# A change to a kernel

A Trainium2 kernel in raw Bass. Each change is traced through the code before it is run; then its result is given, and at the end why.

## The inputs

From the reference program:

~~~python
D_MODEL = 2048
BATCH = 1
SEQ = 512
DEPTH = 1
CHUNK = 64
Q_BLOCK = 128
ROPE_THETA = 10000.0
EPS = 1e-6
MIX_WIDTH = D_MODEL
HEAD_DIM = 128
A_WIDTH = MIX_WIDTH // 2
B_WIDTH = MIX_WIDTH - A_WIDTH
A_HEADS = A_WIDTH // HEAD_DIM
B_HEADS = B_WIDTH // HEAD_DIM
IDX_HEADS = 16
IDX_DIM = 64
TOPK_MAX = 256
SPLITS = (A_WIDTH, A_WIDTH, A_WIDTH, A_WIDTH, IDX_HEADS * IDX_DIM, IDX_DIM, IDX_HEADS,
          B_WIDTH, B_WIDTH, B_WIDTH, B_WIDTH)
N_IN = sum(SPLITS)
DEPTH_2 = 2
SB_HEADS = 8
SB_HEAD_DIM = 128
SB_WIDTH = SB_HEADS * SB_HEAD_DIM
POOL_WINDOWS = (2, 4, 8, 16)
POOL_GROUPS = len(POOL_WINDOWS)
POOL_WIDTH = D_MODEL - SB_WIDTH
POOL_GROUP_DIM = POOL_WIDTH // POOL_GROUPS
MIX_WIDTH_2 = SB_WIDTH + POOL_WIDTH
EVEN_IN = 4 * SB_WIDTH + 2 * POOL_WIDTH
BLOCK_Q = 128
RWKV_HEAD_DIM = 64
RWKV_HEADS = D_MODEL // RWKV_HEAD_DIM
DECAY_LORA = 96
ICLR_LORA = 96
GN_EPS = 64e-5
L2_EPS = 1e-12
LN_EPS = 1e-5
DEEPNORM_ALPHA = (2 * DEPTH_2) ** 0.25
def setup_inputs(seed=0):
    out = dict(first_inputs(seed))
    for name, value in second_inputs(seed + 1).items():
        if name != "x":
            out[name + "_2"] = value
    return out
def setup_inputs(seed=0):
    import zlib
    import numpy as np
    out = dict(_drawn_inputs(seed))
    spreads = {}
    factors = {'ada_b': 4.129,
     'norm_g': 8.0,
     'q_norm_g': 8.0,
     'k_norm_g': 8.0,
     'idx_k_norm_g': 8.0,
     'hgrn_lb_logits': 8.0,
     'hgrn_norm_g': 8.0,
     'ev_pool_scale_2': 4.14,
     'od_w1_2': 8.0,
     'od_w2_2': 8.0,
     'od_a0_2': 8.0,
     'od_k_k_2': 36.091,
     'od_k_a_2': 6.318,
     'od_gn_w_2': 6.85,
     'od_gn_b_2': 25.707}
    for name, (base, spread) in spreads.items():
        noise = np.random.default_rng([zlib.crc32(name.encode()), seed]).standard_normal(out[name].shape)
        drawn = base * np.exp(spread * noise) if base else spread * noise
        out[name] = jnp.asarray(drawn.astype(out[name].dtype))
    for name, factor in factors.items():
        out[name] = (out[name] * factor).astype(out[name].dtype)
    return out
~~~

## The kernel

This version passes the check below. Parts that the changes do not touch are left out, as marked.

~~~python
import math
from contextlib import ExitStack
import numpy as np
import concourse.bass as bass
from concourse import mybir
F32 = mybir.dt.float32
F32R = mybir.dt.float32r
I32 = mybir.dt.int32
ACT = mybir.ActivationFunctionType
ALU = mybir.AluOpType
AX = mybir.AxisListType
P = 128
SEQ = 512
# ... lines 14 to 19 stand in the diff
HEADS = 8
HD = 128
IDX_HEADS, IDX_DIM, N_SEL = 16, 64, 128
CH = 64
# ... lines 24 to 29 left out
IDX_SCALE = IDX_DIM ** -0.5
# ... lines 31 to 34 left out
G_KW = 0
G_QI = 1
G_ATT = G_QI + 2
G_HG = G_ATT + HEADS
G_OUT1 = G_HG + HEADS
G_EVA = G_OUT1 + 4
# ... lines 41 to 47 stand in the diff
_at = 0
for _name, _n in (("c", 16), ("ada_b", 48), ("norm_g", 16), ("qg", 1), ("kg", 1), ("ikg", 1), ("lb0", 8),
                  ("lb1", 8), ("hg", 1), ("pscale", 8), ("mu", 96), ("w0", 16), ("a0", 16), ("k_k", 16),
                  ("k_a", 16), ("r_k", 16), ("gn_w", 16), ("gn_b", 16), ("ln_g", 32), ("ln_b", 32), ("freq", 2)):
    COLS[_name] = _at
    _at += _n
NCOLS = _at
# ... lines 55 to 67 left out
COL_O = [sum(COL_W[:b]) for b in range(TB)]
CAUSAL = sum(ROW_W)
def wait(eng, sem, value):
    if not isinstance(value, int) or value > 0:
# ... lines 72 to 78 stand in the diff
            return ctx.enter_context(nc.sbuf_tensor(name, shape, dt))
        def sem(name):
            return ctx.enter_context(nc.semaphore(name))
        x1_d = nc.dram_tensor("x1_scratch", (KT, P, SEQ), F32).ap()
        rkvg_d = nc.dram_tensor("rkvg_scratch", (4, KT, P, SEQ), F32).ap()
        at = (nc.sbuf_base + 31) // 32 * 32
        WS = sb("WS", [P, (2 * KT + 4 * SKT) * SEQ])
# ... lines 86 to 90 left out
        WH = [placed(f"WH{r}", [P, SKT, GC], (2 * KT + SKT * r) * SEQ) for r in range(2)]
        WL = [placed(f"WL{r}", [P, SKT, GC], (2 * KT + SKT * (2 + r)) * SEQ) for r in range(2)]
        X = sb("X", [P, KT * SEQ])
        RAW = [sb(f"RAW{r}", [P, SKT * GC]) for r in range(2)]
        NWK = 18
        WK = sb("WK", [P, NWK * SEQ])
        TBL = sb("TBL", [P, CAUSAL + 4 * SEQ])
        COL = sb("COL", [P, NCOLS])
        MOD = sb("MOD", [P, 48])
# ... lines 100 to 105 left out
        OMU = sb("OMU", [P, 6 * KT])
        PJ = ctx.enter_context(nc.psum_tensor("PJ", [P, 4, SEQ], F32))
        AB = ctx.enter_context(nc.psum_tensor("AB", [P, 4, SEQ], F32))
# ... lines 109 to 111 left out
        def col(name, i=0):
            return COL[:, bass.ds(COLS[name] + i, 1)]
        def wk(i, n=1):
            return WK[:, i * SEQ:(i + n) * SEQ]
# ... lines 116 to 123 left out
        consts_in = sem("consts_in")
        x_in = sem("x_in")
        ada_in = [sem(f"ada_in{r}") for r in range(4)]
        cols_in = sem("cols_in")
        ada_used = sem("ada_used")
        ada_added = sem("ada_added")
        ones_set = sem("ones_set")
        row_sum = sem("row_sum")
# ... lines 132 to 138 stand in the diff
        x_sd = sem("x_sd")
        raw_in = [sem(f"raw_in{r}") for r in range(2)]
        wh_ready = sem("wh_ready")
        wl_ready = sem("wl_ready")
        slot_done = sem("slot_done")
        evac_a = sem("evac_a")
        evac_d = sem("evac_d")
        src_ready = sem("src_ready")
        xh_ready = sem("xh_ready")
        xl_ready = sem("xl_ready")
        table_in = sem("table_in")
        band_in = sem("band_in")
        S = {}
        def s(name):
            if name not in S:
                S[name] = sem(name)
            return S[name]
# ... lines 156 to 163 left out
        def ada_pe(pe, cg, b, squares=False):
            wait(pe, row_out, cg - 1)
            for k in range(SLOTS):
                pe.wait_ge(ada_in[k], 16 * cg + 16)
                for j in range(ADA_PE):
                    at = (k * SKT + j) * SEQ
# ... lines 170 to 187 left out
        def ada_act(act, cg, b):
            act.wait_ge(row_sum, cg + 1)
            wait(act, row_used, cg - 1)
            nc.scalar.activation(ada_row(b), AB[0:1, 2 + b, :], ACT.Copy).then_inc(row_out, 1)
        def ada_dve(dve, cg, b):
            wait(dve, row_sum, cg - 1)
            for k in range(SLOTS):
# ... lines 195 to 197 left out
                w, c = WK[:, (SKT * k + ADA_PE) * SEQ:SKT * (k + 1) * SEQ], SILU[:, SKT * k + ADA_PE:SKT * (k + 1)]
                if k == 0:
                    nc.vector.tensor_scalar(ada_sum(b), w, c, None, ALU.mult).then_inc(ada_added, 1)
# ... lines 201 to 207 stand in the diff
                wait(pe, xl_ready, KT * refill + SKT * (k + 1))
            wait(pe, wl_ready, g + 1)
# ... lines 210 to 249 stand in the diff
            evac()
            if steps is not None:
# ... lines 252 to 266 stand in the diff
            evac()
            if steps is not None:
# ... lines 269 to 275 stand in the diff
            for kt in tiles:
                wait(act, src_ready, KT * e + kt + 1)
                if kt % SKT == 0:
                    wait(act, slot_done, SLOTS * (G - 1) + kt // SKT + 1)
                nc.scalar.activation(tile(XH, kt), src(kt), ACT.Copy).then_inc(xh_ready, 1)
        def dve_refill(dve, e, src, tiles=range(KT)):
            for kt in tiles:
                wait(dve, xh_ready, KT * e + kt + 1)
                nc.vector.tensor_tensor(tile(XL, kt), src(kt), tile(XH, kt).bitcast(F32),
                                        ALU.subtract).then_inc(xl_ready, 1)
        def evac_act_plain(n0, n1, scale0=1.0):
            def f():
                if scale0 != 1.0:
                    nc.scalar.activation(wk(0), PJ[:, 0, :], ACT.Copy, scale=scale0)
                    nc.scalar.activation(wk(1), PJ[:, 1, :], ACT.Copy).then_inc(evac_a, 1)
                else:
                    nc.scalar.activation(WK[:, n0 * SEQ:n1 * SEQ].rearrange("p (b n) -> p b n", n=SEQ),
                                         PJ[:, n0:n1, :], ACT.Copy).then_inc(evac_a, 1)
            return f
        def evac_dve_plain(n0, n1):
            def f():
                nc.vector.tensor_copy(WK[:, n0 * SEQ:n1 * SEQ].rearrange("p (b n) -> p b n", n=SEQ),
                                      PJ[:, n0:n1, :]).then_inc(evac_d, 1)
            return f
# ... lines 300 to 418 left out
        def kw_act_pre(act):
            nc.scalar.drain()
            nc.scalar.activation(wk(4), wk(0), ACT.Square).then_inc(ix("sq"), 1)
# ... lines 422 to 436 left out
        def qi_pe(pe, u, k):
# ... lines 438 to 445 left out
            elif k == 1:
                wait(pe, ix("roped"), u + 1)
                n = 0
                for hh in range(8):
                    lo = (hh % 2) * IDX_DIM
# ... lines 451 to 458 left out
        def qi_act(act, u, k):
            if k == 1:
                for n in range(32):
# ... lines 462 to 464 left out
                    nc.scalar.activation(wk(13 + n % 2)[:, 0:ROW_W[b]], AB[:, n % 4, 0:ROW_W[b]], ACT.Relu,
                                         scale=IDX_SCALE).then_inc(ix("relu"), 1)
# ... lines 467 to 667 left out
        def out_act(act, g, n, gate, bank):
            def f():
                wait(act, s("res_added"), g)
                for j in (2, 3):
                    scale = MOD[:, bass.ds(32 + n + j, 1)] if gate else 1.0
                    m = nc.scalar.activation(wk(14 + j), bank[:, j, :], ACT.Copy, scale=scale)
                m.then_inc(evac_a, 1)
            return f
        def out_dve(dve, g, n, kind, bank, G):
            def f():
                if kind != 3:
                    wait(dve, s("res_in"), 16 * g + 16)
                for j in range(4):
                    if j == 2:
                        wait(dve, evac_a, G + 1)
                    y = bank[:, j, :] if j < 2 else wk(14 + j)
                    x = tile(X, n + j)
                    if kind == 1:
                        if j < 2:
                            m = nc.vector.scalar_tensor_tensor(x, y, MOD[:, bass.ds(32 + n + j, 1)], wk(j), ALU.mult,
                                                               ALU.add)
                        else:
                            m = nc.vector.tensor_tensor(x, y, wk(j), ALU.add)
                    else:
                        m = nc.vector.scalar_tensor_tensor(x, x if kind == 3 else wk(j), ALPHA, y, ALU.mult, ALU.add)
                    if j == 1:
                        m.then_inc(evac_d, 1)
                if kind == 1:
                    dve.drain().then_inc(s("res_added"), 1)
                else:
                    dve.drain().then_inc(s("res_added"), 1)
                    for j in range(4):
                        nc.vector.tensor_tensor(SUM, SUM, tile(X, n + j), ALU.add)
                        dve.drain()
            return f
# ... lines 703 to 788 left out
        def sb_dve(dve, h, k):
# ... lines 790 to 792 left out
            elif k == 1:
                z, a, sp = (WK[:, i * SEQ:i * SEQ + CAUSAL] for i in (4, 7, 10))
# ... lines 795 to 827 left out
        def pool_act_pre(act, g, G):
            wait(act, evac_d, G + 1)
            wait(act, s("mix_done"), PBASE + g)
            nc.scalar.activation(wk(14, 2), wk(2, 2), ACT.Silu).then_inc(pk("gs"), 1)
        def pool_pe(pe, g, k):
            if k == 0:
                wait(pe, evac_a, G_POOL + 1 + g)
# ... lines 835 to 849 left out
            elif k == 2:
                wait(pe, pk("copied"), g + 1)
                wait(pe, pk("w_in"), 16 * g + 16)
# ... lines 853 to 856 left out
                m.then_inc(pk("mixed"), 1)
        def pool_act(act, g, k):
            if k == 0:
                wait(act, pk("u_t"), g + 1)
                nc.scalar.activation(wk(4), AB[:, 0, :], ACT.Copy).then_inc(pk("u_a"), 1)
            elif k == 1:
                wait(act, pk("pooled"), g + 1)
                nc.scalar.activation(blocks4(wk(6, 2)), AB[:, 2:4, :], ACT.Copy).then_inc(pk("copied"), 1)
        blocks4 = lambda a: a.rearrange("p (b n) -> p b n", n=SEQ)
        def pool_dve(dve, g, k):
# ... lines 867 to 869 left out
            elif k == 2:
                wait(dve, pk("mixed"), g + 1)
# ... lines 872 to 876 left out
        s("mix_scaled")
        ZERO = SC[:, 5:6]
        def mix_act(act, e, k, G):
# ... lines 880 to 897 stand in the diff
                nc.scalar.activation(blocks4(wk(0, 2)), bank[:, 0:2, :], ACT.Copy).then_inc(evac_a, 1)
            return f
        def rw_dve(dve, n, bank):
            def f():
                wait(dve, s("rk_stored"), 16 * n)
                nc.vector.tensor_copy(blocks4(wk(2, 2)), bank[:, 2:4, :]).then_inc(evac_d, 1)
            return f
        def ws(i, n=1):
            buf, first = ((WS, 0) if i < 48 else (RAW[0], 48) if i < 52 else (RAW[1], 52) if i < 56 else
# ... lines 907 to 912 left out
        bank = lambda i: PJ[:, i, :] if i < 4 else AB[:, i - 4, :]
# ... lines 914 to 1021 left out
        def products(b, lhs, rhs, done, width=P):
# ... lines 1023 to 1184 left out
        def wv_dve(dve, p, more):
# ... lines 1186 to 1209 left out
            for c in range(1, NCH - 1):
                dve.wait_ge(wv("hop"), 6 * p + c)
                STT(wc(T_S, c + 1), bank(c % 2)[:, 0:P], DEC[:, c:c + 1], wc(T_GG, c), ALU.mult,
                    ALU.add).then_inc(wv("st"), 1)
# ... lines 1214 to 1218 left out
            V(ws(T_O), ws(T_O), bank(2), ALU.subtract).then_inc(wv("oc"), 1)
# ... lines 1220 to 1226 left out
            V(tile(WK, p), ws(T_O), ws(T_GS), ALU.mult).then_inc(wv("done"), 1)
# ... lines 1228 to 1234 left out
        def _(sp):
            sp.dma_start(COL[:, :], cols_d).then_inc(cols_in, 16)
            for k in range(SLOTS):
                sp.dma_start(WK[:, k * 4 * SEQ:(k + 1) * 4 * SEQ], ada_d[0, k]).then_inc(ada_in[k], 16)
            sp.dma_start(MAT[:, :], mats_d).then_inc(consts_in, 16)
            sp.dma_start(CI[:, :], causal_i_d).then_inc(consts_in, 16)
            sp.dma_start(MASK.bitcast(I32)[:, 0:SEQ], positions).then_inc(consts_in, 16)
            for q in range(4):
                sp.dma_start(X[:, q * 4 * SEQ:(q + 1) * 4 * SEQ].rearrange("p (k n) -> p k n", n=SEQ),
                             xT.rearrange("(k p) n -> p k n", p=P)[:, q * 4:(q + 1) * 4, :]).then_inc(x_in, 16)
            with sp.Fori(1, ADA_GROUPS) as cg:
                for k in range(SLOTS):
                    sp.wait_ge(ada_used, SLOTS * (cg - 1) + (k + 1))
                    sp.wait_ge(ada_added, SLOTS * (cg - 1) + (k + 1))
# ... lines 1249 to 1264 stand in the diff
            wv_load(sp, 0)
            wv_load_lora(sp, 0)
            with sp.Fori(0, PAIRS - 1) as p:
                sp.wait_ge(wv("lora"), p + 1)
                wv_load_lora(sp, p + 1)
                sp.wait_ge(wv("free"), p + 1)
# ... lines 1271 to 1277 stand in the diff
            sp.wait_ge(s("out_stored"), 16 * KT)
        @block.gpsimd
        def _(pool):
            pool.wait_ge(ix("roped"), 2)
            pool.dma_start(RESET, rows_d[:, 0:SEQ]).then_inc(table_in, 16)
            pool.wait_ge(s("mix_done"), HEADS)
            pool.dma_start(BAND, band_d).then_inc(band_in, 16)
            pool.wait_ge(s("mix_done"), 2 * HEADS)
            for g in range(4):
                wait(pool, s("res_added"), g)
                src = xT.rearrange("(k p) n -> p k n", p=P)
                pool.dma_start(blocks4(wk(0, 4)), src[:, 4 * g:4 * g + 4, :]).then_inc(s("res_in"), 16)
                pool.wait_ge(s("res_added"), g + 1)
                pool.dma_start(x1_d[4 * g:4 * g + 4].rearrange("k p n -> p k n"),
                               blocks4(X[:, 4 * g * SEQ:4 * (g + 1) * SEQ])).then_inc(s("res_stored"), 16)
            for g in range(4):
                pool.wait_ge(s("mix_done"), PBASE if g == 0 else PBASE + g)
                pool.dma_start(WP, wpool_d[g]).then_inc(pk("w_in"), 16)
# ... lines 1296 to 1301 left out
            for n in range(16):
                m, g = n // 4, n % 4
                pool.wait_ge(evac_a, G_RW + n + 1)
                pool.wait_ge(evac_d, G_RW + n + 1)
                pool.dma_start(rkvg_d[m, 4 * g:4 * g + 4].rearrange("k p n -> p k n"),
                               blocks4(wk(0, 4))).then_inc(s("rk_stored"), 16)
            pool.wait_ge(s("rk_stored"), 256)
            pool.wait_ge(wl_ready, SLOTS * G_OUT3)
            pool.wait_ge(slot_done, SLOTS * G_OUT3)
            pool.dma_start(RSET, rows_d[:, 0:SEQ]).then_inc(s("reset_in"), 16)
# ... lines 1312 to 1316 left out
        def _(pe):
# ... lines 1318 to 1336 left out
            def pe_out(G0, refill, steps=None):
                pe_group(pe, G0, refill=refill, bank=PJ, ago=1, steps=steps)
                pe_group(pe, G0 + 1, bank=AB, ago=1)
                with pe.Fori(1, 2) as i:
                    pe_group(pe, G0 + 2 * i, bank=PJ, ago=1)
                    pe_group(pe, G0 + 2 * i + 1, bank=AB, ago=1)
# ... lines 1343 to 1349 left out
            pe_group(pe, G_POOL, steps=lambda k: sb_pe(pe, HEADS - 1, k))
            with pe.Fori(1, 4) as g:
                pe_group(pe, G_POOL + g, steps=lambda k: pool_pe(pe, g - 1, k))
            for k in range(5):
# ... lines 1354 to 1364 stand in the diff
                pe_inputs(pe, 0, i)
            for i in range(9):
                pe_matrices(pe, 0, i)
# ... lines 1368 to 1374 stand in the diff
            act.wait_ge(cols_in, 16)
            nc.scalar.activation(SILU, COL[:, COLS["c"]:COLS["c"] + KT], ACT.Silu).then_inc(silu_c, 1)
            ada_act(act, 0, 0)
            for kt in range(KT):
# ... lines 1379 to 1381 left out
                nc.scalar.activation(wk(16 + kt % 2), tile(X, kt), ACT.Square).then_inc(x_sq, 1)
# ... lines 1383 to 1385 left out
            for j, t in enumerate((COS, SIN, COSI, SINI)):
                nc.scalar.activation(t, t, ACT.Sin)
            nc.scalar.drain().then_inc(angles, 1)
# ... lines 1389 to 1404 stand in the diff
                      pre=lambda: att_act_pre(act, 0, G_ATT))
            with act.Fori(1, HEADS) as h:
                act_group(act, G_ATT + h, evac_act_plain(0, 2), steps=lambda k: att_act(act, h - 1, k),
                          pre=lambda: att_act_pre(act, h, G_ATT + h))
            act_group(act, G_HG, evac_act_plain(0, 2), steps=lambda k: att_act(act, HEADS - 1, k),
                      pre=lambda: hg_act_pre(act, 0, G_HG))
            with act.Fori(1, HEADS) as h:
                act_group(act, G_HG + h, evac_act_plain(0, 2), steps=lambda k: hg_act(act, h - 1, k),
                          pre=lambda: hg_act_pre(act, h, G_HG + h))
            for k in range(3):
                act_refill(act, 1, lambda kt: tile(X, kt), G_OUT1, range(SKT * k, SKT * (k + 1)))
                if k == 0:
# ... lines 1417 to 1426 stand in the diff
            act_group(act, G_EVA, evac_act_plain(0, 2, ATT_SCALE), pre=lambda: sb_act_pre(act, 0, G_EVA))
            with act.Fori(1, HEADS) as h:
                act_group(act, G_EVA + h, evac_act_plain(0, 2, ATT_SCALE), steps=lambda k: sb_act(act, h - 1, k),
                          pre=lambda: sb_act_pre(act, h, G_EVA + h))
            act_group(act, G_POOL, evac_act_plain(0, 2), steps=lambda k: sb_act(act, HEADS - 1, k),
                      pre=lambda: pool_act_pre(act, 0, G_POOL))
            with act.Fori(1, 4) as g:
                act_group(act, G_POOL + g, evac_act_plain(0, 2), steps=lambda k: pool_act(act, g - 1, k),
                          pre=lambda: pool_act_pre(act, g, G_POOL + g))
# ... lines 1436 to 1454 stand in the diff
            act.wait_ge(wv("zero"), 2)
            for i in range(LEVELS):
                act_inputs(act, 0, i)
            act_matrices(act, 0)
            with act.Fori(0, PAIRS - 1) as p:
                wv_act(act, p, True)
            wv_act(act, PAIRS - 1, False)
# ... lines 1462 to 1468 stand in the diff
            for j, b in enumerate((PJ, AB)):
                act_group(act, G_OUT3 + 2 + j, out_act(act, 10 + j, 8 + 4 * j, False, b), last=j == 1)
            ln_act(act, 1)
        @block.vector
        def _(dve):
# ... lines 1474 to 1480 left out
            nc.vector.tensor_scalar(OMU[:, :], COL[:, COLS["mu"]:COLS["mu"] + 6 * KT], -1.0, 1.0, ALU.mult, ALU.add)
# ... lines 1482 to 1507 left out
            for cg in range(5, 9):
                ada_dve(dve, cg, cg % 2)
                if cg == 5:
                    dve.wait_ge(x_sd, 1)
                    nc.vector.reciprocal(wk(16), wk(16))
                    dve.drain()
                for kt in range(4 * (cg - 5), 4 * (cg - 4)):
                    nc.vector.tensor_tensor(tile(X, kt), tile(X, kt), wk(16), ALU.mult)
            ada_dve(dve, 9, 1)
# ... lines 1517 to 1524 stand in the diff
            dve.drain()
            nc.vector.tensor_tensor(LB[:, :], LB[:, :], SMALL[:, 64:72], ALU.mult)
            dve.drain()
            nc.vector.tensor_scalar(OMLB[:, :], LB[:, :], -1.0, 1.0, ALU.mult, ALU.add)
            dve.wait_ge(row_used, ADA_GROUPS)
            nc.vector.tensor_tensor(MOD[:, :], AB[:, 1, 0:48], COL[:, COLS["ada_b"]:COLS["ada_b"] + 48], ALU.add)
            dve.drain()
            nc.vector.scalar_tensor_tensor(MOD[:, 16:32], MOD[:, 16:32], 1.0,
# ... lines 1533 to 1546 stand in the diff
                if k:
                    dve_split(dve, G_ATT, k + 1)
                qi_dve(dve, 1, k)
# ... lines 1550 to 1553 left out
            dve_group(dve, G_HG, evac_dve_plain(2, 4), steps=lambda k: att_dve(dve, HEADS - 1, k),
                      pre=lambda: hg_dve_pre(dve, 0))
            with dve.Fori(1, HEADS) as h:
                dve_group(dve, G_HG + h, evac_dve_plain(2, 4), steps=lambda k: hg_dve(dve, h - 1, k),
                          pre=lambda: hg_dve_pre(dve, h))
            dve.drain().then_inc(src_ready, KT - 1)
            for k in range(3):
                dve_refill(dve, 1, lambda kt: tile(X, kt), range(SKT * k, SKT * (k + 1)))
                if k == 0:
# ... lines 1563 to 1573 stand in the diff
            dve.drain().then_inc(src_ready, KT)
            dve_refill(dve, 2, lambda kt: tile(X, kt))
            dve_group(dve, G_EVA, evac_dve_plain(2, 4))
            with dve.Fori(1, HEADS) as h:
                dve_group(dve, G_EVA + h, evac_dve_plain(2, 4), steps=lambda k: sb_dve(dve, h - 1, k))
            dve_group(dve, G_POOL, evac_dve_plain(2, 4), steps=lambda k: sb_dve(dve, HEADS - 1, k))
            with dve.Fori(1, 4) as g:
                dve_group(dve, G_POOL + g, evac_dve_plain(2, 4), steps=lambda k: pool_dve(dve, g - 1, k))
            for k in range(5):
                pool_dve(dve, 3, k)
            dve.drain().then_inc(src_ready, KT)
# ... lines 1585 to 1603 stand in the diff
            dve.wait_ge(wv("zero"), 2)
            for i in range(6):
                dve_inputs(dve, 0, i)
# ... lines 1607 to 1610 left out
            with dve.Fori(0, PAIRS - 1) as p:
                wv_dve(dve, p, True)
            wv_dve(dve, PAIRS - 1, False)
            nc.vector.memset(SUM, 0.0)
# ... lines 1615 to 1621 stand in the diff
                    dve_group(dve, G, out_dve(dve, 8 + 2 * i + j, 8 * i + 4 * j, 3, b, G))
            for j, b in enumerate((PJ, AB)):
                G = G_OUT3 + 2 + j
                dve_group(dve, G, out_dve(dve, 10 + j, 8 + 4 * j, 3, b, G), last=j == 1)
            ln_dve(dve, 1)
def constants():
# ... lines 1628 to 1650 left out
        for first in range(2):
# ... lines 1652 to 1656 left out
    for j, half in enumerate((64, 32)):
        inv = (10000.0 ** (-np.arange(half, dtype=np.float32) / np.float32(half)).astype(np.float64)).astype(np.float32)
        freq[:, j] = inv[i % half]
    return mats, causal, np.ascontiguousarray(reset), band.reshape(P, -1), freq
# ... lines 1661 to 1667 stand in the diff
         od_r_k_2, od_gn_w_2, od_gn_b_2, od_w_o_2, ln_g_2, ln_b_2):
    mats, causal, reset, band, freq = constants()
    cols = np.concatenate(
        [by_channel(c), by_channel(ada_b), by_channel(norm_g), by_channel(q_norm_g), by_channel(k_norm_g),
         by_channel(np.tile(np.asarray(idx_k_norm_g).reshape(-1), 2)), by_channel(hgrn_lb_logits),
         by_channel(hgrn_norm_g), by_channel(ev_pool_scale_2),
# ... lines 1674 to 1693 stand in the diff
        for h in range(HEADS):
            put(np.concatenate([w_in[:, base + 1024 * i + P * h:base + 1024 * i + P * (h + 1)] for i in range(4)],
                               axis=1))
    for g in range(4):
        put(np.asarray(w_out)[0][:, GC * g:GC * (g + 1)])
    for h in range(HEADS):
        put(np.concatenate([ev[:, 1024 * i + P * h:1024 * i + P * (h + 1)] for i in range(4)], axis=1))
    for g in range(4):
# ... lines 1702 to 1713 stand in the diff
    return {
# ... lines 1715 to 1721 stand in the diff
    from concourse.bass_utils import run_bass_kernel_spmd as _run
    nc = _bacc.Bacc("TRN2", target_bir_lowering=False, num_devices=1)
    arrays = pack(**{k: np.asarray(v) for k, v in inputs.items()})
# ... lines 1725 to 1730 left out
~~~

## The check

Each version is built for the chip and then run in the instruction-level simulator with its race detector on. The run must end, and the outputs must be finite and agree with the reference within bounds. A version can fail by a data race, a semaphore race, a deadlock, NaN or inf, wrong values, a read of memory that it has not written, or a refusal by the build. The simulator fills memory that was never written with NaN and refuses most reads of bytes that still belong to an earlier tile.

## Change 1, to the kernel above

~~~diff
--- before.py
+++ after.py
@@ -14,6 +14,8 @@
 D = 2048
 KT = D // P
 TB = SEQ // P
+LORA = 96
+KW_W = 256
 SLOTS = 4
 SKT = KT // SLOTS
 GC = 512
@@ -41,7 +43,7 @@
 G_POOL = G_EVA + HEADS
 G_OUT2 = G_POOL + 4
 G_LORA = G_OUT2 + 4
-G_RW = G_LORA + 2
+G_RW = G_LORA + 1
 G_OUT3 = G_RW + 16
 GROUPS = G_OUT3 + 4
 COLS = {}
@@ -72,7 +74,7 @@
         eng.wait_ge(sem, value)
 def tile(buf, i):
     return buf[:, bass.ds(i * SEQ, SEQ)]
-def build(nc, xT, positions, cols_d, mats_d, causal_i_d, rows_d, band_d, wpool_d, lora_d, ada_d, w_d, out):
+def build(nc, xT, positions, cols_d, mats_d, causal_i_d, rows_d, band_d, wpool_d, lora_d, lora1_d, kw_d, ada_d, w_d, out):
     ctx = ExitStack()
     with ctx:
         def sb(name, shape, dt=F32):
@@ -132,7 +134,6 @@
         row_out = sem("row_out")
         row_used = sem("row_used")
         silu_c = sem("silu_c")
-        mod_done = sem("mod_done")
         angles = sem("angles")
         x_sq = sem("x_sq")
         x_sq_used = sem("x_sq_used")
@@ -201,7 +202,9 @@
                 else:
                     nc.vector.scalar_tensor_tensor(ada_sum(b), w, c, ada_sum(b), ALU.mult,
                                                    ALU.add).then_inc(ada_added, 1)
-        def pe_slot(pe, G, k, refill=None, tiles=4, bank=None):
+        def narrow(buf, w):
+            return buf[:, 0:SKT * w].rearrange("p (j n) -> p j n", j=SKT)
+        def pe_slot(pe, G, k, refill=None, tiles=4, bank=None, width=P):
             bank = PJ if bank is None else bank
             g = SLOTS * G + k
             if refill is not None:
@@ -210,40 +213,58 @@
             for n in range(tiles):
                 for j in range(SKT):
                     kt = SKT * k + j
-                    hi = WH[k % 2][:, j, n * P:(n + 1) * P]
-                    lo = WL[k % 2][:, j, n * P:(n + 1) * P]
+                    hi = WH[k % 2][:, j, n * width:(n + 1) * width]
+                    lo = WL[k % 2][:, j, n * width:(n + 1) * width]
                     xh, xl = tile(XH, kt), tile(XL, kt)
                     first, last = k == 0 and j == 0, k == SLOTS - 1 and j == SKT - 1
-                    nc.tensor.matmul(bank[:, n, :], hi, xh, start=first, stop=False)
-                    nc.tensor.matmul(bank[:, n, :], hi, xl, start=False, stop=False)
-                    m = nc.tensor.matmul(bank[:, n, :], lo, xh, start=False, stop=last)
+                    nc.tensor.matmul(bank[0:width, n, :], hi, xh, start=first, stop=False)
+                    nc.tensor.matmul(bank[0:width, n, :], hi, xl, start=False, stop=False)
+                    m = nc.tensor.matmul(bank[0:width, n, :], lo, xh, start=False, stop=last)
             m.then_inc(slot_done, 1)
-        def pe_group(pe, G, steps=None, refill=None, tiles=4, bank=None, ago=0):
+        def pe_group(pe, G, steps=None, refill=None, tiles=4, bank=None, ago=0, width=P):
             wait(pe, evac_a, G - ago)
             wait(pe, evac_d, G - ago)
             for k in range(SLOTS):
-                pe_slot(pe, G, k, refill, tiles, bank)
+                pe_slot(pe, G, k, refill, tiles, bank, width)
                 if steps is not None:
                     steps(k)
             if steps is not None:
                 steps(4)
-        def act_split(act, G, k):
+        def act_split(act, G, k, w=GC):
             g = SLOTS * G + k
             wait(act, raw_in[k % 2], 16 * (2 * G + k // 2 + 1))
             wait(act, slot_done, g - 1)
-            nc.scalar.activation(WH[k % 2][:, :, :], RAW[k % 2][:, :].rearrange("p (j n) -> p j n", j=SKT),
-                                 ACT.Copy).then_inc(wh_ready, 1)
-        def dve_split(dve, G, k):
+            nc.scalar.activation(WH[k % 2][:, :, 0:w], narrow(RAW[k % 2], w), ACT.Copy).then_inc(wh_ready, 1)
+        def dve_split(dve, G, k, w=GC):
             g = SLOTS * G + k
             wait(dve, wh_ready, g + 1)
-            nc.vector.tensor_tensor(WL[k % 2][:, :, :], RAW[k % 2][:, :].rearrange("p (j n) -> p j n", j=SKT),
-                                    WH[k % 2][:, :, :].bitcast(F32), ALU.subtract).then_inc(wl_ready, 1)
-        def act_group(act, G, evac, steps=None, pre=None, last=False):
+            nc.vector.tensor_tensor(WL[k % 2][:, :, 0:w], narrow(RAW[k % 2], w),
+                                    WH[k % 2][:, :, 0:w].bitcast(F32), ALU.subtract).then_inc(wl_ready, 1)
+        s("lora_scaled")
+        def dve_lora_split(dve, G, k):
+            raw = narrow(RAW[k % 2], 4 * LORA)
+            wait(dve, raw_in[k % 2], 16 * (2 * G + k // 2 + 1))
+            for m in range(2):
+                at = COLS["mu"] + KT * m + SKT * k
+                nc.vector.tensor_tensor(raw[:, :, (2 + m) * LORA:(3 + m) * LORA], raw[:, :, m * LORA:(m + 1) * LORA],
+                                        COL[:, at:at + SKT].unsqueeze(2).to_broadcast([P, SKT, LORA]), ALU.mult)
+            dve.drain()
+            nc.vector.tensor_tensor(raw[:, :, 0:2 * LORA], raw[:, :, 0:2 * LORA], raw[:, :, 2 * LORA:4 * LORA],
+                                    ALU.subtract).then_inc(s("lora_scaled"), 1)
+            dve_split(dve, G, k, 4 * LORA)
+        def act_kw_split(act, G, k):
+            act_split(act, G, k, KW_W)
+        def dve_kw_split(dve, G, k):
+            dve_split(dve, G, k, KW_W)
+        def act_lora_split(act, G, k):
+            act.wait_ge(s("lora_scaled"), k + 1)
+            act_split(act, G, k, 4 * LORA)
+        def act_group(act, G, evac, steps=None, pre=None, last=False, split=act_split, next_split=act_split):
             for k in range(SLOTS):
                 if 0 < k < SLOTS - 1:
-                    act_split(act, G, k + 1)
+                    split(act, G, k + 1)
                 elif k and not last:
-                    act_split(act, G + 1, 0)
+                    next_split(act, G + 1, 0)
                 if k < SLOTS - 1 and steps is not None:
                     steps(k)
             wait(act, slot_done, SLOTS * (G + 1))
@@ -252,15 +273,15 @@
                 steps(3)
                 steps(4)
             if not last:
-                act_split(act, G + 1, 1)
+                next_split(act, G + 1, 1)
             if pre is not None:
                 pre()
-        def dve_group(dve, G, evac, steps=None, pre=None, last=False):
+        def dve_group(dve, G, evac, steps=None, pre=None, last=False, split=dve_split, next_split=dve_split):
             for k in range(SLOTS):
                 if 0 < k < SLOTS - 1:
-                    dve_split(dve, G, k + 1)
+                    split(dve, G, k + 1)
                 elif k and not last:
-                    dve_split(dve, G + 1, 0)
+                    next_split(dve, G + 1, 0)
                 if k < SLOTS - 1 and steps is not None:
                     steps(k)
             wait(dve, slot_done, SLOTS * (G + 1))
@@ -269,7 +290,7 @@
                 steps(3)
                 steps(4)
             if not last:
-                dve_split(dve, G + 1, 1)
+                next_split(dve, G + 1, 1)
             if pre is not None:
                 pre()
         def act_refill(act, e, src, G, tiles=range(KT)):
@@ -880,18 +901,25 @@
             for kt in range(SKT * k, SKT * (k + 1)):
                 wait(act, xl_ready, KT * e + kt - 7)
                 nc.scalar.activation(wk(4 + kt % 8), tile(X, kt), ACT.Identity, bias=ZERO,
-                                     scale=OMU[:, bass.ds(KT * (e - 4) + kt, 1)]).then_inc(s("mix_scaled"), 1)
+                                     scale=OMU[:, bass.ds(KT * (e - 3) + kt, 1)]).then_inc(s("mix_scaled"), 1)
             act_refill(act, e, lambda kt: wk(4 + kt % 8), G, range(SKT * k, SKT * (k + 1)))
         def mix_dve(dve, e, k):
             for kt in range(SKT * k, SKT * (k + 1)):
                 mixed = wk(4 + kt % 8)[:, 1:SEQ]
-                wait(dve, s("mix_scaled"), KT * (e - 4) + kt + 1)
-                nc.vector.scalar_tensor_tensor(mixed, tile(X, kt)[:, 0:SEQ - 1], col("mu", KT * (e - 4) + kt),
+                wait(dve, s("mix_scaled"), KT * (e - 5) + kt + 1)
+                nc.vector.scalar_tensor_tensor(mixed, tile(X, kt)[:, 0:SEQ - 1], col("mu", KT * (e - 3) + kt),
                                                mixed, ALU.mult, ALU.add).then_inc(src_ready, 1)
             dve_refill(dve, e, lambda kt: wk(4 + kt % 8), range(SKT * k, SKT * (k + 1)))
         TW, TA = TBL[:, 4 * SEQ:5 * SEQ], TBL[:, 5 * SEQ:6 * SEQ]
-        LORA = 96
         s("rk_stored")
+        def lora_act(act):
+            nc.scalar.activation(blocks4(wk(12, 2))[0:LORA], AB[0:LORA, 2:4, :], ACT.Copy).then_inc(evac_a, 1)
+        def lora_dve(dve):
+            dve.wait_ge(evac_a, G_LORA + 1)
+            for m, t in enumerate((TW, TA)):
+                nc.vector.tensor_copy(t[0:LORA, 0:1], AB[0:LORA, m, 0:1])
+                nc.vector.tensor_tensor(t[0:LORA, 1:SEQ], AB[0:LORA, m, 1:SEQ], wk(12 + m)[0:LORA, 0:SEQ - 1], ALU.add)
+            dve.drain().then_inc(evac_d, 1)
         def rw_act(act, n, bank):
             def f():
                 wait(act, s("rk_stored"), 16 * n)
@@ -1249,16 +1277,26 @@
                     sp.dma_start(WK[:, k * 4 * SEQ:(k + 1) * 4 * SEQ],
                                  ada_d[bass.ds(cg, 1), k, :, :].rearrange("a p n -> (a p) n")
                                  ).then_inc(ada_in[k], 16)
-            for k in range(SLOTS):
-                wait(sp, wl_ready, k - 1)
-                sp.dma_start(RAW[k % 2][:, :], w_d[0, k]).then_inc(raw_in[k % 2], 16)
-            def w_load(G):
+            def w_load_narrow(G, weights, w):
+                for k in range(SLOTS):
+                    wait(sp, wl_ready, SLOTS * G + (k - 1))
+                    sp.dma_start(RAW[k % 2][:, 0:SKT * w], weights[k]).then_inc(raw_in[k % 2], 16)
+            def w_load_lora(G):
                 for k in range(SLOTS):
                     sp.wait_ge(wl_ready, SLOTS * G + (k - 1))
-                    sp.dma_start(RAW[k % 2][:, :], w_d[bass.ds(G, 1), k, :, :].rearrange("a p n -> (a p) n")
+                    sp.dma_start(narrow(RAW[k % 2], 4 * LORA)[:, :, 0:2 * LORA],
+                                 lora1_d[k].rearrange("p (j n) -> p j n", j=SKT)).then_inc(raw_in[k % 2], 16)
+            def w_load(G, first=G_QI):
+                for k in range(SLOTS):
+                    sp.wait_ge(wl_ready, SLOTS * G + (k - 1))
+                    sp.dma_start(RAW[k % 2][:, :], w_d[bass.ds(G - first, 1), k, :, :].rearrange("a p n -> (a p) n")
                                  ).then_inc(raw_in[k % 2], 16)
-            with sp.Fori(1, G_OUT3) as G:
+            w_load_narrow(G_KW, kw_d, KW_W)
+            with sp.Fori(G_QI, G_LORA) as G:
                 w_load(G)
+            w_load_lora(G_LORA)
+            with sp.Fori(G_RW, G_OUT3) as G:
+                w_load(G, G_QI + 1)
             sp.wait_ge(s("rk_stored"), 256)
             sp.wait_ge(wl_ready, SLOTS * G_OUT3)
             sp.wait_ge(slot_done, SLOTS * G_OUT3)
@@ -1271,7 +1309,7 @@
                 wv_load(sp, p + 1)
             sp.wait_ge(wv("done"), PAIRS)
             with sp.Fori(G_OUT3, GROUPS) as G:
-                w_load(G)
+                w_load(G, G_QI + 1)
             for kt in range(KT):
                 sp.wait_ge(s("ln_out"), KT + kt + 1)
                 sp.dma_start(out[kt], tile(X, kt)).then_inc(s("out_stored"), 16)
@@ -1354,11 +1392,10 @@
                 pool_pe(pe, 3, k)
             pe_out(G_OUT2, 3)
             ln_pe(pe, 0)
-            pe_group(pe, G_LORA, refill=4, tiles=1)
-            pe_group(pe, G_LORA + 1, refill=5, tiles=1, bank=AB, ago=1)
+            pe_group(pe, G_LORA, refill=4, bank=AB, ago=1, width=LORA)
             with pe.Fori(0, 4) as m:
                 for g in range(4):
-                    pe_group(pe, G_RW + 4 * m + g, refill=6 + m if g == 0 else None, bank=(PJ, AB)[g % 2], ago=1)
+                    pe_group(pe, G_RW + 4 * m + g, refill=5 + m if g == 0 else None, bank=(PJ, AB)[g % 2], ago=1)
             pe.wait_ge(evac_a, G_OUT3)
             pe.wait_ge(evac_d, G_OUT3)
             for i in range(LEVELS):
@@ -1368,7 +1405,7 @@
             with pe.Fori(0, PAIRS - 1) as p:
                 wv_pe(pe, p, True)
             wv_pe(pe, PAIRS - 1, False)
-            pe_out(G_OUT3, 10)
+            pe_out(G_OUT3, 9)
             ln_pe(pe, 1)
         @block.scalar
         def _(act):
@@ -1389,16 +1426,16 @@
             act.wait_ge(x_sq_used, KT)
             nc.scalar.activation(wk(16), AB[:, 0, :], ACT.Sqrt, bias=SC[:, 0:1]).then_inc(x_sd, 1)
             nc.scalar.activation(SMALL[:, 64:80], COL[:, COLS["lb0"]:COLS["lb0"] + 16], ACT.Exp)
-            nc.scalar.drain().then_inc(mod_done, 1)
+            nc.scalar.drain().then_inc(x_sd, 1)
             ada_act(act, 5, 1)
             with act.Fori(3, ADA_GROUPS // 2) as i:
                 for b in range(2):
                     ada_act(act, 2 * i + b, b)
             act.wait_ge(consts_in, 48)
             for k in range(2):
-                act_split(act, 0, k)
+                act_split(act, 0, k, KW_W)
             act_refill(act, 0, lambda kt: tile(X, kt), 0)
-            act_group(act, G_KW, evac_act_plain(0, 1), pre=lambda: kw_act_pre(act))
+            act_group(act, G_KW, evac_act_plain(0, 1), pre=lambda: kw_act_pre(act), split=act_kw_split)
             act_group(act, G_QI, evac_act_plain(0, 2), steps=lambda k: kw_act(act, k))
             act_group(act, G_QI + 1, evac_act_plain(0, 2), steps=lambda k: qi_act(act, 0, k))
             act_group(act, G_ATT, evac_act_plain(0, 2), steps=lambda k: qi_act(act, 1, k),
@@ -1417,10 +1454,13 @@
                     hg_act(act, HEADS - 1, 0)
                 hg_act(act, HEADS - 1, k + 1)
             hg_act(act, HEADS - 1, 4)
-            def act_out(G0, done, gate):
-                with act.Fori(0, 2) as i:
+            def act_out(G0, done, gate, next_split=act_split):
+                with act.Fori(0, 1) as i:
                     for j, bank in enumerate((PJ, AB)):
                         act_group(act, G0 + 2 * i + j, out_act(act, done + 2 * i + j, 8 * i + 4 * j, gate, bank))
+                for j, bank in enumerate((PJ, AB)):
+                    act_group(act, G0 + 2 + j, out_act(act, done + 2 + j, 8 + 4 * j, gate, bank),
+                              next_split=next_split if j else act_split)
             act_refill(act, 1, lambda kt: tile(X, kt), G_OUT1, range(KT - SKT, KT))
             act_out(G_OUT1, 0, True)
             act_refill(act, 2, lambda kt: tile(X, kt), G_EVA)
@@ -1436,19 +1476,18 @@
             for k in range(5):
                 pool_act(act, 3, k)
             act_refill(act, 3, lambda kt: tile(X, kt), G_OUT2)
-            act_out(G_OUT2, 4, False)
+            act_out(G_OUT2, 4, False, act_lora_split)
             ln_act(act, 0)
             act.drain()
-            for k in range(SLOTS):
-                mix_act(act, 4, k, G_LORA)
-            act_group(act, G_LORA, lambda: nc.scalar.activation(TW, PJ[:, 0, :], ACT.Tanh).then_inc(evac_a, 1),
-                      steps=lambda k: k < SLOTS and mix_act(act, 5, k, G_LORA + 1))
-            act_group(act, G_LORA + 1, lambda: nc.scalar.drain().then_inc(evac_a, 1),
-                      steps=lambda k: k < SLOTS and mix_act(act, 6, k, G_RW))
+            act_refill(act, 4, lambda kt: tile(X, kt), G_LORA)
+            act_group(act, G_LORA, lambda: lora_act(act), steps=lambda k: k < SLOTS and mix_act(act, 5, k, G_RW),
+                      split=act_lora_split)
+            act.wait_ge(evac_d, G_LORA + 1)
+            nc.scalar.activation(TW[0:LORA], TW[0:LORA], ACT.Tanh)
             with act.Fori(0, 3) as m:
                 for g in range(4):
                     act_group(act, G_RW + 4 * m + g, rw_act(act, 4 * m + g, (PJ, AB)[g % 2]),
-                              steps=(lambda k: k < SLOTS and mix_act(act, 7 + m, k, G_RW + 4 * m + 4)) if g == 3
+                              steps=(lambda k: k < SLOTS and mix_act(act, 6 + m, k, G_RW + 4 * m + 4)) if g == 3
                               else None)
             for g in range(4):
                 act_group(act, G_RW + 12 + g, rw_act(act, 12 + g, (PJ, AB)[g % 2]), last=g == 3)
@@ -1462,7 +1501,7 @@
             act.wait_ge(wv("done"), PAIRS)
             for k in range(2):
                 act_split(act, G_OUT3, k)
-            act_refill(act, 10, lambda kt: wk(kt), G_OUT3)
+            act_refill(act, 9, lambda kt: wk(kt), G_OUT3)
             with act.Fori(0, 1) as i:
                 for j, b in enumerate((PJ, AB)):
                     act_group(act, G_OUT3 + 2 * i + j, out_act(act, 8 + 2 * i + j, 8 * i + 4 * j, False, b))
@@ -1517,8 +1556,8 @@
             with dve.Fori(5, ADA_GROUPS // 2) as i:
                 for b in range(2):
                     ada_dve(dve, 2 * i + b, b)
-            nc.vector.drain().then_inc(x_sd, 1)
-            dve.wait_ge(mod_done, 1)
+            nc.vector.drain()
+            dve.wait_ge(x_sd, 2)
             nc.vector.tensor_tensor(LB[:, :], SMALL[:, 64:72], SMALL[:, 72:80], ALU.add)
             dve.drain()
             nc.vector.reciprocal(LB[:, :], LB[:, :])
@@ -1533,14 +1572,14 @@
                                            COL[:, COLS["norm_g"]:COLS["norm_g"] + 16], ALU.add, ALU.mult)
             dve.drain()
             for k in range(2):
-                dve_split(dve, 0, k)
+                dve_kw_split(dve, 0, k)
             for k in range(SLOTS):
                 tiles = range(SKT * k, SKT * (k + 1))
                 for kt in tiles:
                     nc.vector.tensor_scalar(tile(X, kt), tile(X, kt), MOD[:, 16 + kt:17 + kt], MOD[:, kt:kt + 1],
                                             ALU.mult, ALU.add).then_inc(src_ready, 1)
                 dve_refill(dve, 0, lambda kt: tile(X, kt), tiles)
-            dve_group(dve, G_KW, evac_dve_plain(1, 2))
+            dve_group(dve, G_KW, evac_dve_plain(1, 2), split=dve_kw_split)
             dve_group(dve, G_QI, evac_dve_plain(2, 4), steps=lambda k: kw_dve(dve, k))
             dve_group(dve, G_QI + 1, evac_dve_plain(2, 4), steps=lambda k: qi_dve(dve, 0, k))
             for k in range(3):
@@ -1563,11 +1602,15 @@
                     hg_dve(dve, HEADS - 1, 0)
                 hg_dve(dve, HEADS - 1, k + 1)
             hg_dve(dve, HEADS - 1, 4)
-            def dve_out(G0, done, kind):
-                with dve.Fori(0, 2) as i:
+            def dve_out(G0, done, kind, next_split=dve_split):
+                with dve.Fori(0, 1) as i:
                     for j, bank in enumerate((PJ, AB)):
                         G = G0 + 2 * i + j
                         dve_group(dve, G, out_dve(dve, done + 2 * i + j, 8 * i + 4 * j, kind, bank, G))
+                for j, bank in enumerate((PJ, AB)):
+                    G = G0 + 2 + j
+                    dve_group(dve, G, out_dve(dve, done + 2 + j, 8 + 4 * j, kind, bank, G),
+                              next_split=next_split if j else dve_split)
             dve.drain().then_inc(src_ready, 1)
             dve_refill(dve, 1, lambda kt: tile(X, kt), range(KT - SKT, KT))
             dve_out(G_OUT1, 0, 1)
@@ -1585,19 +1628,18 @@
             dve_refill(dve, 3, lambda kt: tile(X, kt))
             nc.vector.memset(SUM, 0.0)
             dve.drain()
-            dve_out(G_OUT2, 4, 2)
+            dve_out(G_OUT2, 4, 2, dve_lora_split)
             ln_dve(dve, 0)
-            for k in range(SLOTS):
-                mix_dve(dve, 4, k)
-            dve.wait_ge(s("ln_out"), KT)
-            dve_group(dve, G_LORA, lambda: dve.drain().then_inc(evac_d, 1),
-                      steps=lambda k: k < SLOTS and mix_dve(dve, 5, k))
-            dve_group(dve, G_LORA + 1, lambda: nc.vector.tensor_copy(TA, AB[:, 0, :]).then_inc(evac_d, 1),
-                      steps=lambda k: k < SLOTS and mix_dve(dve, 6, k))
+            for kt in range(KT):
+                dve.wait_ge(s("ln_out"), kt + 1)
+                nc.vector.drain().then_inc(src_ready, 1)
+                dve_refill(dve, 4, lambda kt: tile(X, kt), range(kt, kt + 1))
+            dve_group(dve, G_LORA, lambda: lora_dve(dve), steps=lambda k: k < SLOTS and mix_dve(dve, 5, k),
+                      split=dve_lora_split)
             with dve.Fori(0, 3) as m:
                 for g in range(4):
                     dve_group(dve, G_RW + 4 * m + g, rw_dve(dve, 4 * m + g, (PJ, AB)[g % 2]),
-                              steps=(lambda k: k < SLOTS and mix_dve(dve, 7 + m, k)) if g == 3 else None)
+                              steps=(lambda k: k < SLOTS and mix_dve(dve, 6 + m, k)) if g == 3 else None)
             for g in range(4):
                 dve_group(dve, G_RW + 12 + g, rw_dve(dve, 12 + g, (PJ, AB)[g % 2]), last=g == 3)
             dve.wait_ge(s("reset_in"), 16)
@@ -1615,7 +1657,7 @@
             dve.drain().then_inc(src_ready, KT)
             for k in range(2):
                 dve_split(dve, G_OUT3, k)
-            dve_refill(dve, 10, lambda kt: wk(kt))
+            dve_refill(dve, 9, lambda kt: wk(kt))
             with dve.Fori(0, 1) as i:
                 for j, b in enumerate((PJ, AB)):
                     G = G_OUT3 + 2 * i + j
@@ -1661,7 +1703,8 @@
 def by_channel(v):
     return np.ascontiguousarray(np.asarray(v).reshape(-1, P).T)
 def pack_group(w):
-    return w.reshape(SLOTS, SKT, P, GC).transpose(0, 2, 1, 3).reshape(SLOTS, P, SKT * GC)
+    n = w.shape[1]
+    return np.ascontiguousarray(w.reshape(SLOTS, SKT, P, n).transpose(0, 2, 1, 3).reshape(SLOTS, P, SKT * n))
 def pack(x, c, positions, ada_w, ada_b, norm_g, w_in, q_norm_g, k_norm_g, idx_k_norm_g, hgrn_lb_logits,
          hgrn_norm_g, w_out, ev_w_in_2, ev_w_pool_2, ev_pool_scale_2, ev_w_out_2, od_mu_2, od_w_r_2, od_w_k_2,
          od_w_v_2, od_w_g_2, od_w0_2, od_w1_2, od_w2_2, od_a0_2, od_a1_2, od_a2_2, od_k_k_2, od_k_a_2,
@@ -1674,20 +1717,20 @@
          by_channel(np.asarray(od_mu_2)[0][[1, 4, 0, 2, 3, 5]]), by_channel(od_w0_2),
          by_channel(od_a0_2), by_channel(od_k_k_2), by_channel(od_k_a_2), by_channel(od_r_k_2),
          by_channel(od_gn_w_2), by_channel(od_gn_b_2), by_channel(ln_g_2), by_channel(ln_b_2), freq], axis=1)
-    w = np.empty((GROUPS, SLOTS, P, SKT * GC), np.float32)
+    w = np.empty((GROUPS - 2, SLOTS, P, SKT * GC), np.float32)
     w_in, ev, at = np.asarray(w_in)[0], np.asarray(ev_w_in_2)[0], 0
     def put(columns):
         nonlocal at
         w[at] = pack_group(columns)
         at += 1
-    def padded(*parts):
-        z = np.zeros((D, GC), np.float32)
+    def padded(width, *parts):
+        z = np.zeros((D, width), np.float32)
         for first, a in parts:
             z[:, first:first + a.shape[1]] = a
         return z
     iq = 4 * 1024
     ik, iw, rq = iq + 1024, iq + 1088, iq + 1104
-    put(padded((0, w_in[:, ik:iw]), (64, w_in[:, ik:iw]), (128, w_in[:, iw:rq])))
+    kw = pack_group(padded(KW_W, (0, w_in[:, ik:iw]), (64, w_in[:, ik:iw]), (128, w_in[:, iw:rq])))
     for g in range(2):
         put(w_in[:, iq + GC * g:iq + GC * (g + 1)])
     for base in (0, rq):
@@ -1702,12 +1745,11 @@
         put(np.concatenate([ev[:, b + 256 * g:b + 256 * (g + 1)] for b in (4096, 5120)], axis=1))
     for g in range(4):
         put(np.asarray(ev_w_out_2)[0][:, GC * g:GC * (g + 1)])
-    for m in (od_w1_2, od_a1_2):
-        put(padded((0, np.asarray(m)[0])))
     for m in (od_w_r_2, od_w_k_2, od_w_v_2, od_w_g_2, od_w_o_2):
         for g in range(4):
             put(np.asarray(m)[0][:, GC * g:GC * (g + 1)])
-    assert at == GROUPS
+    assert at == GROUPS - 2
+    lora1 = pack_group(np.concatenate([np.asarray(od_w1_2)[0], np.asarray(od_a1_2)[0]], axis=1))
     ada = np.stack([pack_group(np.asarray(ada_w)[0][:, GC * g:GC * (g + 1)]) for g in range(ADA_GROUPS)])
     lora = np.concatenate([np.asarray(od_w2_2)[0], np.asarray(od_a2_2)[0]], axis=1)
     wpool = np.asarray(ev_w_pool_2)[0].reshape(4, 2, P, 256).transpose(0, 2, 1, 3).reshape(4, P, SEQ)
@@ -1715,7 +1757,7 @@
         "xT": np.ascontiguousarray(np.asarray(x)[0].T),
         "positions": np.ascontiguousarray(np.broadcast_to(np.asarray(positions), (P, SEQ))),
         "cols": np.ascontiguousarray(cols), "mats": mats, "causal": causal, "rows": reset, "band": band,
-        "wpool": np.ascontiguousarray(wpool), "lora": np.ascontiguousarray(lora), "ada": ada, "w": w,
+        "wpool": np.ascontiguousarray(wpool), "lora": np.ascontiguousarray(lora), "lora1": lora1, "kw": kw, "ada": ada, "w": w,
     }
 def kernel(**inputs):
     import concourse.bacc as _bacc
~~~

### Trace

1. Hunks in order.
   - Constants: `LORA`, `KW_W`; `G_RW = G_LORA + 1`, so one group fewer.
   - `build` gains `lora1_d`, `kw_d`; `mod_done` goes.
   - `narrow`; `pe_slot`/`pe_group` get `width` (WH, WL columns, bank rows).
   - Splits get `w`; new `dve_lora_split`, `act_lora_split`, kw splits (RAW, WH, WL, `lora_scaled`); the groups get `split`, `next_split`.
   - `mix_*`: indices `e-3` and `e-5`. New `lora_act`, `lora_dve` (AB, wk(12), wk(13), TW, TA).
   - SP: kw load, lora load, `w_d` offsets.
   - PE: one LORA group in AB; refills renumbered.
   - ACT: `x_sd` replaces `mod_done`; kw splits; `act_out` peeled; one LORA group; Tanh in place.
   - DVE: the mirror of ACT.
   - Host: `pack_group`, `w` of GROUPS-2, `kw`, `lora1`.

2. Weight indices. Groups 1 to G_LORA-1 read `w_d[G-1]`; the last is index G_LORA-2. G_RW reads `w_d[G_RW-2]` = G_LORA-1, the next row. The last group GROUPS-1 reads GROUPS-3, the last row of GROUPS-2. The host omits exactly kw and lora from `put`. The returned order `lora, lora1, kw, ada, w` matches the parameters. The line that declares the DRAM tensors is left out.

3. RAW ring. Slot k of G is loaded after `wl_ready >= 4G+k-1`, that is after the split two slots earlier. LORA still posts 16 per slot, two per buffer, so `16 * (2 * G + k // 2 + 1)` stays true for G_RW. Does any split read unwritten RAW? kw loads columns 0:1024 and `narrow(...,256)` reads 0:1024. Lora DMA fills 0:192 of each 384-wide block; the multiplies fill 192:384. All 1536 columns are written.

4. `dve_lora_split` order. DVE waits `raw_in`, multiplies into 192:384, drains, subtracts in place, increments `lora_scaled`. ACT waits `k + 1` and copies to WH; DVE waits `wh_ready` before WL. The Trainium skill's Vector page says a same-engine read-after-write is unsafe without a wait. Here the `dve.drain()` stands between the multiplies and the subtraction, and the later WL read comes behind `wh_ready`, which follows the subtraction's completion. Broadcast `[P, SKT, LORA]` matches `raw[:, :, m*96:(m+1)*96]`. All operands start at partition 0.

5. The algebra. mu order `[1, 4, 0, 2, 3, 5]` puts decay at m=0 and iclr at m=1. Columns 0:192 hold W(1-mu), 192:384 hold W·mu. Banks 0,1 multiply x now; banks 2,3 multiply x, to be shifted. `lora_dve` adds column s-1 of bank 2+m to column s of bank m, with column 0 copied alone. This equals the old mix before the product. The other four streams start at `KT*(5-3)` = entry 2, and end at e=8, entry 5: index 95 of 96.

6. AB with `ago=1` at G_LORA. `pe_out` puts G_OUT2+3 in AB, and `evac >= G_LORA-1` covers only up to G_OUT2+2. Can PE overwrite AB too early? The first matmul also waits `xl_ready >= 64+4` from `refill=4`. That xl comes after `dve_out`, `ln_dve` and `ln_out` on DVE, and after `xh_ready`, which ACT raises only after `ln_act` and a drain. Both evacuations of AB, and any LN reads of PSUM by these engines, are therefore over. The refill wait closes it.

7. Next groups. G_RW uses PJ; G_RW+1 uses AB and waits `evac_* >= G_RW`, so both `lora_act` and the drained `lora_dve` are complete. `lora_dve` waits `evac_a >= G_LORA+1` before reading banks 0,1, so ACT and DVE do not touch AB together. M=96 writes quadrants 0 to 2, and readers take rows 0:96 only.

8. Counters. `src_ready`: e=0 to 3 sum to 64; the e=4 loop adds one per kt to 80; mixes e=5..8 bring 144; the last drain brings 160, meeting e=9. `mix_scaled` starts at zero with e=5 and waits `kt + 1`. xh and xl follow with e=9 for OUT3.

9. Deadlock in LORA. At k=0 ACT runs mix 0, needing PE slot 0, already supplied. At k=1 ACT waits `lora_scaled` 3; DVE gives it after its step 0, which needs only ACT's step 0. At k=2 ACT waits 4; DVE has finished step 1 against ACT's step 1. Slot 3 is split before step 2, whose refill needs slots through 2. DVE then waits `evac_a`, which ACT gives after its own step 2. Before the group, lora slot 0 is split at k=3 of G_OUT2+3, needing `wl_ready = 4*G_LORA-1`, reached after that group's slot 2. No cycle appears.

10. e=4 refill. DVE waits `ln_out` kt+1, posts `src_ready`, then waits xh. ACT enters its refill after `ln_act` and drain. The first mix of e=5, kt=0, waits `xl_ready >= 73`, behind LN on DVE. Its buffers are wk 4..11, so wk(12) and wk(13) stay apart.

11. `x_sd`. Both increments are now on ACT: Sqrt, then a drain after Exp. DVE's wait for 1 is met by Sqrt, its wait for 2 only by the drain, so SMALL is ready. The removed DVE increment has no waiter in any printed line; some PE lines are left out.

12. TW. Tanh runs after `evac_d >= G_LORA+1`, so the DVE writes have landed. It carries no increment itself, but later ACT evacuations raise `evac_a`, and ACT is strict FIFO. Rows 96:128 of TW and TA are no longer written; their readers are left out, though `lora` has 96 rows per matrix. The kw `pe_group` line is left out too; only banks 0,1 are evacuated, which fits 256 columns.

13. Weighing. No printed line yields a fault. The riskiest new access is the LORA matmul into AB under `ago=1`, closed by the `xl_ready` wait of `refill=4`. The residual doubt lies in unprinted readers of TW/TA and the tile count of G_KW. The forecast is a pass.

Verdict before the run: it passes the check (chance of passing: 79 in 100).

### Result

The version passed the check. It also gave the right result on a Trainium2 chip.

## Why change 1 passed

A near version deadlocked:

~~~text
DeadlockException: Deadlock detected!
simulate(): machine quiescent with 18 timeline(s) still parked — deadlock:
  core 0 I-12090: parked on SemWait { wait: SyncWait { sync_type: semaphore, id: 126, ant_name: Some("xh_ready"), wait_mode: sem_ge_imm, wait_value: Some(161), wait_reg: None }, receive_overhead_ns: 7 }
  core 0 I-12267: parked on SemWait { wait: SyncWait { sync_type: semaphore, id: 96, ant_name: Some("barrier_Pool_Activation_PE_DVE_SP_gather"), wait_mode: sem_ge_imm, wait_value: Some(4), wait_reg: None }, receive_overhead_ns: 8 }
[cut]
~~~

From that version to this one:

~~~diff
--- before.py
+++ after.py
@@ -1658,5 +1658,5 @@
             for k in range(2):
                 dve_split(dve, G_OUT3, k)
-            dve_refill(dve, 10, lambda kt: wk(kt))
+            dve_refill(dve, 9, lambda kt: wk(kt))
             with dve.Fori(0, 1) as i:
                 for j, b in enumerate((PJ, AB)):
~~~

The easiest break is the renumbering of refills. Merging two LORA groups into one removes one refill, so every later target of `src_ready`, `xh_ready` and `xl_ready` drops by 16. The code decides it: `dve_refill` waits `wait(dve, xh_ready, KT * e + kt + 1)`, and only `act_refill` raises `xh_ready`, once per tile.

In the passing version, e = 0 to 8 give 9 × 16 = 144 increments. `act_refill(act, 9, lambda kt: wk(kt), G_OUT3)` adds 16, to 160. `dve_refill(dve, 9, lambda kt: wk(kt))` waits for 145 to 160, and `pe_out(G_OUT3, 9)` waits for `xl_ready` 148 to 160. On the producer side `src_ready` reaches 64 after e = 3, 80 after e = 4, 144 after the mixes, and 160 after the last drain.

The near version kept `dve_refill(dve, 10, lambda kt: wk(kt))`. Its first wait is 16 × 10 + 0 + 1 = 161, the value at which I-12090 is parked on `xh_ready`. The total never passes 160, so DVE posts no further `xl_ready` and PE cannot start the first OUT3 slot. I-12267, on the `barrier_Pool_Activation_PE_DVE_SP_gather` semaphore, is likely only an engine waiting at the end for the others; the message does not name its engine.

The trace in hindsight. Step 8 decided it: `src_ready` 64, 80, 144, 160 recounts correctly, and its closing words put `xh_ready` and `xl_ready` at e=9. It did not quote the DVE refill line or compute 161 against 160. Step 12 left the readers of rows 96 to 128 of TW and TA and the tile count of the kw group open, and step 11 left some PE lines unseen. The pass settles these for the simulator, and the right result on the chip agrees for that run.

To carry over. When a change removes one round from a sequence whose waits are computed from an index, recount the index at every later call on each engine, producer and consumer, and compare the first wait with the total that the producers can reach.
